# A change to a kernel

A Trainium2 kernel in Tile. Each change is traced through the code before it is run; then its result is given, and at the end why.

## The inputs

From the reference program:

~~~python
D_MODEL = 1024
BATCH = 1
SEQ = 2048
DEPTH = 1
HEAD_DIM = 64
N_Q_HEADS = 8
N_KV_HEADS = 2
Q_PER_KV = N_Q_HEADS // N_KV_HEADS
ATTN_WIDTH = N_Q_HEADS * HEAD_DIM
KV_WIDTH = N_KV_HEADS * HEAD_DIM
WINDOW = 128
ATTN_BLOCK = 128
ROPE_THETA = 10000.0
SSM_HEADS = 8
SSM_HEAD_DIM = 64
SSM_WIDTH = SSM_HEADS * SSM_HEAD_DIM
SSM_GROUPS = 2
HEADS_PER_GROUP = SSM_HEADS // SSM_GROUPS
D_STATE = 128
CONV_WIDTH = 4
CHUNK = 128
CONV_CH = SSM_WIDTH + 2 * SSM_GROUPS * D_STATE
MIX_WIDTH = ATTN_WIDTH + SSM_WIDTH
IN_PROJ = ATTN_WIDTH + 2 * KV_WIDTH + SSM_WIDTH + CONV_CH + SSM_HEADS
D_FF = -(-8 * D_MODEL // (3 * 256)) * 256
N_MOD = 6
EPS = 1e-6
kernel_name = "hymba_swa_sink_ssd_adaln_layer"
~~~

The reference program's inputs, by name, type and shape:

~~~text
x: float32 [1, 2048, 1024]
c: float32 [1, 1024]
positions: int32 [1, 2048]
w_ada: float32 [1, 1024, 6144]
b_ada: float32 [1, 6144]
norm1_w: float32 [1, 1024]
w_in: float32 [1, 1024, 2312]
conv_w: float32 [1, 4, 1024]
conv_b: float32 [1, 1024]
dt_bias: float32 [1, 8]
a_log: float32 [1, 8]
d_skip: float32 [1, 8]
attn_sinks: float32 [1, 8]
ssm_norm_w: float32 [1, 512]
w_out: float32 [1, 1024, 1024]
norm2_w: float32 [1, 1024]
w_gate_up: float32 [1, 1024, 5632]
w_down: float32 [1, 2816, 1024]
final_norm_w: float32 [1024]
~~~

## The kernel

This version passes the check below. Parts that the changes do not touch are left out, as marked.

~~~python
import math
from contextlib import ExitStack
import numpy as np
import concourse.bass as bass
import concourse.tile as tile
from concourse import mybir
from concourse.masks import make_identity
from concourse._compat import with_exitstack
F32 = mybir.dt.float32
F32R = mybir.dt.float32r
I32 = mybir.dt.int32
AF = mybir.ActivationFunctionType
ALU = mybir.AluOpType
P = 128
S = 2048
D = 1024
KT = D // P
T = 512
NB = S // T
NT = T // P
FF = 2816
NF = FF // P
G = 4
# ... lines 24 to 30 stand in the diff
TWO_PI_1 = 6.25
TWO_PI_2 = float((np.float32(2 * math.pi - 6.25).view(np.int32) & np.int32(-4096)).view(np.float32))
# ... lines 33 to 36 left out
def hymba_layer(ctx, tc, xT, crow, pos, wada, vecs, rows, wq, wkv, wz, wx, wo, wgu, wd4, wd2, outT):
    nc = tc.nc
    cst = ctx.enter_context(tc.tile_pool(name="cst", bufs=1))
    wt = ctx.enter_context(tc.tile_pool(name="wt", bufs=1))
    fw = ctx.enter_context(tc.tile_pool(name="fw", bufs=1))
    mixing, projecting = ExitStack(), ExitStack()
    sb = mixing.enter_context(tc.tile_pool(name="mix", bufs=1, side="right"))
    xp = projecting.enter_context(tc.tile_pool(name="mxp", bufs=1))
    ip = projecting.enter_context(tc.tile_pool(name="inp", bufs=1))
    pp = ctx.enter_context(tc.tile_pool(name="pp", bufs=1, space=bass.MemoryType.PSUM))
    dr = ctx.enter_context(tc.tile_pool(name="dr", bufs=1, space=bass.MemoryType.DRAM))
    def big(tag, bufs, dt=F32, pool=sb):
        return pool.tile([P, T], dt, name=tag, tag=tag, bufs=bufs)
    def pair(tag, bufs, dt=F32R, pool=sb):
        two = pool.tile([P, 2, T], dt, name=tag, tag=tag, bufs=bufs)
        return two[:, 0, :], two[:, 1, :]
    def bank(tag, bufs):
        return pp.tile([P, T], F32, name=tag, tag=tag, bufs=bufs)
    def dense():
        return bank("d", 4)
    def side_bank(i):
# ... lines 58 to 63 stand in the diff
        def m1(self):
            return small([P, 2 * P], "m1", self.n1, pool=self.pool)
        def m2(self):
# ... lines 67 to 79 stand in the diff
    nc.sync.dma_start(row, rows.broadcast_to([P, 32]))
    posi = const([P, S // P], "posi", I32, pool=ip)
# ... lines 82 to 86 left out
    ident = const([P, P], "ident", pool=cst)
    make_identity(nc, ident)
    ones = const([P, P], "ones", pool=cst)
# ... lines 90 to 113 left out
    def silu_c(i):
        cs, th = csil[:, i * T:(i + 1) * T], big("s", 3, pool=fw)
        nc.scalar.activation(th, cs, AF.Tanh, scale=0.5)
        nc.vector.scalar_tensor_tensor(cs, th, 1.0, cs, ALU.add, ALU.mult)
    mod = const([P, 48], "mod", pool=cst)
    part = const([P, 48], "part", pool=ip)
    def ada(i, m):
        w = m().rearrange("p h t -> p (h t)").bitcast(F32)
        nc.sync.dma_start(w, wada[i])
        nc.vector.tensor_tensor_reduce(w, w, csil, 0.5, b_ada[:, i:i + 1], ALU.mult, ALU.add, mod[:, i:i + 1])
    def ada_later(i):
        halves = [slice(0, T), slice(T, D)]
# ... lines 126 to 132 stand in the diff
            nc.vector.tensor_tensor_reduce(w, w, csil[:, hs], 0.5, src, ALU.mult, ALU.add, dst)
        yield
    dsh = const([P, 4], "dsh", pool=cst)
    scl1 = const([P, 8], "scl1", pool=ip)
    scl2 = const([P, 8], "scl2", pool=cst)
    sh1, gate1, sh2, gate2 = (mod[:, i * 8:(i + 1) * 8] for i in (0, 2, 3, 5))
    cos = const([P, S // P, HALF], "cos", pool=ip)
    sin = const([P, S // P, HALF], "sin", pool=ip)
    def rope_tables():
        posf = const([P, S // P], "posf", pool=ip)
        nc.vector.tensor_copy(posf, posi)
        ang = big("s", 3, pool=fw)
# ... lines 145 to 151 stand in the diff
            nc.vector.tensor_scalar(k, k, ROUND, turn, ALU.subtract, ALU.subtract)
            nc.vector.scalar_tensor_tensor(r, k, -TWO_PI_1, ang, ALU.mult, ALU.add)
            nc.vector.scalar_tensor_tensor(r, k, -TWO_PI_2, r, ALU.mult, ALU.add)
# ... lines 155 to 160 stand in the diff
        nc.vector.tensor_scalar(a.bitcast(I32), ms.bitcast(I32), 1, None, ALU.logical_shift_right)
        nc.vector.tensor_scalar(y.bitcast(I32), a.bitcast(I32), -1.0, float(0x5F3759DF), ALU.mult, ALU.add)
        if eng is nc.gpsimd:
            eng.tensor_scalar(xh, ms, -0.5, 0.0, ALU.mult, ALU.add)
            for _ in range(3):
                eng.tensor_tensor(a, y, y, ALU.mult)
                eng.tensor_tensor(b, a, xh, ALU.mult)
                eng.tensor_scalar(a, b, 1.0, 1.5, ALU.mult, ALU.add)
                eng.tensor_tensor(y, a, y, ALU.mult)
            return
        for _ in range(3):
# ... lines 172 to 174 left out
    def split(x, into):
        hi, lo = into
        nc.scalar.activation(hi, x, AF.Copy)
        split.last = nc.vector.tensor_tensor(lo, x, hi.bitcast(F32), ALU.subtract)
        return hi, lo
    split_d = {}
    def weight(src, n, key, store):
        two = wt.tile([P, 2, 528], F32R, name="w", tag="w", bufs=SPLIT)
        hi, lo = two[:, 0, :n], two[:, 1, :n]
        if key in split_d:
            nc.sync.dma_start(two[:, :, :n].bitcast(F32), split_d[key])
            return hi, lo
        raw = wt.tile([P, 528], F32, name="raw", tag="raw", bufs=RAW)
        nc.sync.dma_start(raw[:, :n], src)
        nc.scalar.activation(hi, raw[:, :n], AF.Copy)
# ... lines 190 to 197 stand in the diff
        mm3.last = nc.tensor.matmul(out, alo, bhi, start=False, stop=last)
    def square_into(acc, x, first, eng=nc.gpsimd, tmp=tmp):
        if first:
            nc.scalar.activation(acc, x, AF.Square)
        else:
            sq = tmp()[:, 0:x.shape[1]]
            nc.scalar.activation(sq, x, AF.Square)
            eng.tensor_tensor(acc, acc, sq, ALU.add)
    def rstd(acc, eng=nc.vector, st=None):
# ... lines 207 to 212 stand in the diff
        y = small([P, NT], "rstd", 5, pool=cst)[:, 0:n]
        rsqrt(y, ms, n, eng)
        return y
    def spread(y, eng=nc.vector, bc=None):
        dg, n = tmp(), y.shape[1]
        for t in range(n):
            spread.last = eng.tensor_scalar(dg[:, t * P:(t + 1) * P], ident, y[:, t:t + 1], 0.0, ALU.mult, ALU.add)
        bc = (norm_bank() if bc is None else bc)[:, 0:n * P]
        nc.tensor.matmul(bc, ones, dg[:, 0:n * P], start=True, stop=True)
        return bc
    def modulated(x, bc, scale, shift, into):
        h = tmp()
# ... lines 225 to 231 stand in the diff
        load_x.last = nc.sync.dma_start(x, xT[b, d])
        return x
    def halved(two):
        return two[:, 0, :], two[:, 1, :]
# ... lines 236 to 251 stand in the diff
    xs_d = [dr.tile([8, P, T], F32, name=f"xs{b}") for b in range(NB)]
    dt_of = {}
    def staged():
        return small([P, 256], "so", 4, pool=ip)
    def rope(dst, src, heads, gt):
        s4 = src.rearrange("p (h two j) -> p h two j", two=2, j=HALF)
        d4 = dst.rearrange("p (h two j) -> p h two j", two=2, j=HALF)
        tm = big("s", 3, pool=fw)[:, :heads * 64]
        t4 = tm.rearrange("p (h two j) -> p h two j", two=2, j=HALF)
        c = cos[:, gt, :].unsqueeze(1).broadcast_to([P, heads, HALF])
        s = sin[:, gt, :].unsqueeze(1).broadcast_to([P, heads, HALF])
        for i in range(2):
            nc.vector.tensor_tensor(d4[:, :, i, :], s4[:, :, i, :], c, ALU.mult)
# ... lines 265 to 276 stand in the diff
                    ts = slice(t * P, (t + 1) * P)
                    mm3(out, h[k][0][:, ts], h[k][1][:, ts], whi[:, cs], wlo[:, cs],
                        k == 0 and i % per == 0, k == KT - 1 and i % per == per - 1)
            if kp < KT // 2 - 1 and (per == 2 or kp % 2):
                yield
# ... lines 282 to 291 stand in the diff
                        ts = slice(t * P, (t + 1) * P)
                        for c in range(2):
                            cs = slice(e * 256, e * 256 + 256)
                            mm3(qb[t][:, c * 256:c * 256 + 256], h[k][0][:, ts], h[k][1][:, ts],
                                ws[c][0][:, cs], ws[c][1][:, cs], k == 0 and c == 0, k == KT - 1 and c == 1)
                yield
# ... lines 298 to 320 stand in the diff
            ps = dense()
# ... lines 322 to 328 stand in the diff
                    mm3(ps, whi[:, ws], wlo[:, ws], h[k][0], h[k][1], k == 0, k == KT - 1)
            cin = small([P, T + 3], "cin", 2, pool=ip)
            nc.gpsimd.tensor_copy(cin[:, 0:3], halo[:, c, :])
            nc.scalar.copy(cin[:, 3:T + 3], ps)
            nc.gpsimd.tensor_copy(halo[:, c, :], cin[:, T:T + 3])
            cv, th, o = big("s", 3, pool=fw), big("s", 3, pool=fw), big("sx", 2, pool=ip)
            nc.scalar.activation(cv, cin[:, 0:T], AF.Identity, scale=conv_w[:, c, 0:1], bias=conv_b[:, c:c + 1])
            nc.scalar.activation(th, cin[:, 1:1 + T], AF.Copy, scale=conv_w[:, c, 1:2])
            nc.vector.scalar_tensor_tensor(cv, ps, conv_w[:, c, 3:4], cv, ALU.mult, ALU.add)
            nc.vector.scalar_tensor_tensor(th, cin[:, 2:2 + T], conv_w[:, c, 2:3], th, ALU.mult, ALU.add)
# ... lines 339 to 353 stand in the diff
    carry = {"state": None}
    neg_a = const([P, 8], "neg_a")
    k_ring = const([P, 2, 2, 2, P], "k_ring", F32R)
    v_ring = const([P, 4 * 192 + 64], "v_ring", F32R)
    nc.gpsimd.memset(k_ring.bitcast(F32), 0.0)
    nc.gpsimd.memset(v_ring.bitcast(F32), 0.0)
    def steps(b):
        x32 = dt_of[b].rearrange("p t h -> p (t h)")
        scr = tmp()
        u, r, s2, po, av = (scr[:, i * NT * 8:(i + 1) * NT * 8] for i in range(5))
        dt, a = small([P, NT, 8], "dtv", 1), av.rearrange("p (t h) -> p t h", h=8)
        dtf, af = dt.rearrange("p t h -> p (t h)"), a.rearrange("p t h -> p (t h)")
        nc.vector.scalar_tensor_tensor(u, x32, -1.0, x32, ALU.mult, ALU.max)
        nc.scalar.activation(u, u, AF.Exp, scale=-1.0)
        nc.vector.tensor_scalar(r, u, 2.0, None, ALU.add)
        nc.vector.reciprocal(r, r)
        nc.vector.tensor_tensor(u, u, r, ALU.mult)
        nc.vector.tensor_tensor(s2, u, u, ALU.mult)
        nc.vector.tensor_scalar(po, s2, 1.0 / 17, None, ALU.mult)
        for n in (15, 13, 11, 9, 7, 5, 3):
            nc.vector.scalar_tensor_tensor(po, po, 1.0 / n, s2, ALU.add, ALU.mult)
        nc.vector.scalar_tensor_tensor(po, po, 1.0, u, ALU.add, ALU.mult)
        nc.vector.tensor_scalar(u, x32, 0.0, None, ALU.max)
        nc.vector.scalar_tensor_tensor(dtf, po, 2.0, u, ALU.mult, ALU.add)
        nc.vector.tensor_tensor(a, dt, neg_a.unsqueeze(1).broadcast_to([P, NT, 8]), ALU.mult)
        ahi = small([P, NT, 8], "ahi", 1, F32R)
        alo = small([P, NT, 8], "alo", 1)
        nc.vector.tensor_copy(ahi, a)
        nc.vector.tensor_tensor(alo, a, ahi.bitcast(F32), ALU.subtract)
        yield
        ps = bank("st", 1)
        nc.tensor.matmul(ps[:, 0:32], upper, af, start=True, stop=True)
        nc.tensor.matmul(ps[:, 32:64], later, af, start=True, stop=True)
        nc.tensor.matmul(ps[:, 64:96], ones, af, start=True, stop=True)
        ex = small([P, 3, NT, 8], "ex", 1)
        nc.scalar.activation(ex.rearrange("p k t h -> p (k t h)"), ps[:, 0:96], AF.Exp)
        return dt, ahi, alo, ex
# ... lines 391 to 394 left out
    def attentions(b, m):
        late = []
        def values_of(sms, slots, t):
            got = {}
            def turn(j):
                if j % 2 == 0:
                    got["pT"] = [m.m4().rearrange("p h t -> p (h t)").rearrange("p (b j k) -> p b j k", b=4, j=2)
                                 for _ in range(2)]
                transposed(sms[j], got["pT"], len(slots), j % 2)
            def sums(half):
                if half == 0:
# ... lines 406 to 420 stand in the diff
            nc.tensor.transpose(ps[:, 0:P], kv[:, 0:P], ident)
            for r in range(2):
                rs = slice(r * 64, (r + 1) * 64)
                nc.scalar.copy(k_ring[rs, 0, slot, r, :], ps[rs, 0:P])
                nc.vector.tensor_tensor(k_ring[rs, 1, slot, r, :], ps[rs, 0:P],
                                        k_ring[rs, 0, slot, r, :].bitcast(F32), ALU.subtract)
            ps = bank("at", 1)
# ... lines 428 to 432 left out
            nc.vector.scalar_tensor_tensor(qlo, ps, 0.125, qhi.bitcast(F32), ALU.mult, ALU.subtract)
            st = small([P, 4, 8], "ast", 1)
            yield
            sms = []
            for j in range(4):
                if held:
                    held[0](j)
# ... lines 440 to 445 stand in the diff
                    if j == 1:
                        yield
            load_values(kv, slot)
            if held:
                yield
            held = values_of(sms, slots, t)
        for j in range(4):
            held[0](j)
# ... lines 454 to 469 left out
        for i, slot in enumerate(slots):
# ... lines 471 to 493 left out
    def transposed(sm, pT, ns, at):
        ps = bank("at", 1)
# ... lines 496 to 498 left out
        ps = ps[:, :2 * P * ns].rearrange("p (b k) -> p b k", k=P)
        hi, lo = (pT[i][:, 0:2 * ns, at, :] for i in range(2))
        nc.scalar.activation(hi, ps, AF.Copy)
        nc.vector.tensor_tensor(lo, ps, hi.bitcast(F32), ALU.subtract)
    def values(out, pT, slots, half):
        po = bank("am", 1)[:, 0:2 * P]
        for s, slot in enumerate(slots):
            for r in range(2):
                b = 2 * s + r
                vhi, vlo = (v_ring[:, at:at + P] for at in (slot * 192 + r * 64, (2 + slot) * 192 + r * 64))
                phi, plo = (pT[i][:, b].rearrange("p j q -> p (j q)") for i in range(2))
# ... lines 510 to 516 stand in the diff
            hs, u = slice(4 * g, 4 * g + 4), m.m4()
            uhi, ulo = u[:, 0, :], u[:, 1, :]
# ... lines 519 to 532 left out
        def turned(y, o, ts):
            ps = bank("st", 1)
            for c in range(4):
                nc.tensor.transpose(ps[:, c * P:(c + 1) * P], y[:, c * P:(c + 1) * P], ident)
# ... lines 537 to 548 stand in the diff
            ps = bank("st", 1)
            for c in range(4):
                nc.tensor.transpose(ps[:, c * P:(c + 1) * P], x[c], ident)
            xdt, xsd, xdte = m.m2(), m.m2(), m.m2()
# ... lines 553 to 555 left out
            ps = bank("sm", 1)
# ... lines 557 to 575 left out
            if old is not None:
                y = m.m2()
                yo = bank("st", 1)
# ... lines 579 to 581 left out
                nc.vector.tensor_tensor(by_head(y), by_head(yo), bc64(ecs), ALU.mult)
                nc.gpsimd.tensor_tensor(y, y, xsd, ALU.add)
# ... lines 584 to 589 stand in the diff
                                 xdte[:, g * 256:(g + 1) * 256], start=True, stop=True)
            new = big("state", 2)
            if old is not None:
                nc.gpsimd.tensor_tensor(by_head(new), by_head(old), bc64(etot), ALU.mult)
                nc.vector.tensor_tensor(new, new, st, ALU.add)
            else:
                nc.vector.tensor_copy(new, st)
# ... lines 597 to 605 left out
            o = m.m2()
            for g in range(2):
# ... lines 608 to 613 stand in the diff
                gs = slice(g * 256, (g + 1) * 256)
                nc.scalar.activation(y[:, gs], y[:, gs], AF.Copy, scale=rs[:, g:g + 1])
            out = (y, o, ts)
            yield
# ... lines 618 to 655 stand in the diff
        flip[0] += 1
        eng = nc.vector if flip[0] % 2 else nc.gpsimd
        eng.tensor_tensor(lo, x, hi.bitcast(F32), ALU.subtract)
    def halves(x, eng):
        two = wt.tile([P, 2, 528], F32R, name="w", tag="w", bufs=SPLIT)
        hi, lo = two[:, 0, 0:T], two[:, 1, 0:T]
        nc.scalar.activation(hi, x, AF.Copy)
        eng.tensor_tensor(lo, x, hi.bitcast(F32), ALU.subtract)
# ... lines 664 to 668 left out
    def operands(s, ops, bp, bc):
# ... lines 670 to 672 left out
        for k in range(4):
# ... lines 674 to 682 left out
            for name, i, j in (("b11", 0, 0), ("b21", 1, 0), ("b22", 1, 1)):
                hi, lo = ops[name][k]
                nc.scalar.activation(hi, h[i, j], AF.Identity, bias=sh[i])
                nc.vector.scalar_tensor_tensor(lo, h[i, j], sh[i], hi.bitcast(F32), ALU.add, ALU.subtract)
            def keep(name, x):
                hi, lo = ops[name][k]
# ... lines 689 to 756 left out
    def down(b, dn, x_pool):
# ... lines 758 to 762 left out
        for g in range(6):
            n = G if g < 5 else NF - 5 * G
            act = []
            for i in range(n):
                a = tmp()
                nc.sync.dma_start(a, act_d[b // 2][g * G + i, b % 2])
                hi, lo = pair("a", 8, pool=dn)
# ... lines 770 to 772 left out
            def columns(c, ts, w, at, sq=None):
                ps = dense()[:, ts]
                for i in range(n):
                    wc = slice(at + i * P, at + (i + 1) * P)
                    hi, lo = act[i]
# ... lines 778 to 782 left out
            if g < 5:
                for c in range(KT):
                    if g == 0:
                        residual()
                    columns(c, slice(0, T), halves(load_w(wd4[g, c]), nc.gpsimd if c % 2 else nc.vector), 0)
                    if g == 0 and c in (0, 2):
                        norm_of_block_before(b)
                    yield
# ... lines 791 to 797 stand in the diff
                    bc = spread(y, bc=side_bank(3))
                    for d in range(KT):
                        x, o = x2[d][:, ts], tmp()[:, ts]
                        nc.vector.scalar_tensor_tensor(o, x, fw_[:, d:d + 1], bc, ALU.mult, ALU.mult)
                        (nc.scalar if b == NB - 1 and d % 2 else nc.sync).dma_start(outT[b, d][:, ts], o)
                    yield
                for part in range(parts):
                    ts = slice(part * T // parts, (part + 1) * T // parts)
# ... lines 806 to 808 left out
                    if parts > 1:
                        drain(final(ts))
                    else:
                        finish_of[b] = final(ts)
    def norm_of_block_before(b):
        if b - 1 in finish_of:
            with tc.issue_after(mm3.last.ins):
                next(finish_of[b - 1], None)
    def drain(side):
# ... lines 818 to 853 stand in the diff
    def rest_of_ada():
        for i in (*range(16, 24), *range(32, 40), *range(24, 32), *range(40, 48)):
            yield from ada_later(i)
            if i == 39:
                nc.vector.scalar_tensor_tensor(scl2, mod[:, 32:40], 1.0, n2w, ALU.add, ALU.mult)
# ... lines 859 to 873 stand in the diff
            while sides and next(sides[0], sides) is sides:
                sides.pop(0)
    def beside(main, ratio):
        for i, _ in enumerate(main):
            yield i
            tick(ratio)
    def run(main, ratio):
        drain(beside(main, ratio))
    def finish(last):
        while last in sides:
            if next(sides[0], sides) is sides:
                sides.pop(0)
    def both(*gens):
        live = list(gens)
        while live:
            for g in list(live):
                if next(g, g) is g:
                    live.remove(g)
                else:
                    yield
    stepping = {}
# ... lines 895 to 925 stand in the diff
        run(convolved(1, h), MIX)
        run(gated(1, h), MIX)
        mix1 = both(attentions(1, common), ssds(1, stepping[1], extra))
        sides.append(mix1)
        h = nxt
# ... lines 931 to 961 stand in the diff
        for f in range(NF):
            yield from quad(s, f, ops, banks(f))
    with tc.tile_pool(name="b0", bufs=1, reuse_waits="tile") as bp:
        ops = {}
        drain(operands(0, ops, bp, bcs))
        drain(beside(quads(0, ops, lambda f: [dense() for _ in range(4)]), RATIO_UP))
        finish(sides[-1] if sides else None)
    mixing.close()
# ... lines 970 to 976 stand in the diff
            if not sides:
                break
    with tc.tile_pool(name="b1", bufs=1, reuse_waits="tile") as bp:
        ops = {}
        sides.append(operands(1, ops, bp, [spread(y_of[2 + j], bc=side_bank(j)) for j in range(2)]))
        last = sides[-1]
        drain(beside(rest, 0.25))
        finish(last)
        for i, _ in enumerate(quads(1, ops, lambda f: [side_bank(i) if f % 2 else dense() for i in range(4)])):
            if i in (0, 2):
                norm_of_block_before(2)
    drain(down(2, dn, dn))
    x3 = ctx.enter_context(tc.tile_pool(name="x3", bufs=1, reuse_waits="tile"))
    drain(down(3, dn, x3))
_OUTS = [((1, S, D), "float32")]
def _layout(x, c, positions, w_ada, b_ada, norm1_w, w_in, conv_w, conv_b, dt_bias, a_log, d_skip, attn_sinks,
# ... lines 993 to 1015 left out
    wo = w_out[0]
# ... lines 1017 to 1030 left out
def kernel(**inputs):
# ... lines 1032 to 1037 left out
    got = r.results[0]["out_0_dram"]
    return np.ascontiguousarray(got.transpose(0, 3, 1, 2)).reshape(1, S, D)
~~~

## The check

Each version is built for the chip and then run in the instruction-level simulator with its race detector on. The run must end, and the outputs must be finite and agree with the reference within bounds. A version can fail by a data race, a semaphore race, a deadlock, NaN or inf, wrong values, a read of memory that it has not written, or a refusal by the build. The simulator fills memory that was never written with NaN and refuses most reads of bytes that still belong to an earlier tile. Tile gives a tile its slot at its first write; tiles of one tag take their slots in the order in which the code first writes them, while other ready work may be reordered; a deadlock over slots is found when the kernel is built.

## Change 1, to the kernel above

~~~diff
--- before.py
+++ after.py
@@ -24,7 +24,7 @@
 EPS = 1e-6
 NEG = -1e30
 RAW, SPLIT = 5, 6
-TMP, M1, M2, M4 = 9, 3, 8, 4
+TMP, M1, M2, M4 = 8, 3, 8, 4
 MIX, RATIO_UP = 1.1, 0.6
 HALF = 32
 ROPE_THETA = 10000.0
@@ -58,6 +58,8 @@
         return bank(("am", "at", "sm", "st")[i], 1)
     def tmp():
         return big("t", TMP, pool=fw)
+    def sums():
+        return big("acc", 1, pool=fw)
     class tiles:
         def __init__(self, pool, n1, n2, n4):
             self.pool, self.n1, self.n2, self.n4 = pool, n1, n2, n4
@@ -67,13 +69,13 @@
             return big("m2", self.n2, pool=self.pool)
         def m4(self):
             return self.pool.tile([P, 2, T], F32R, name="m4", tag="m4", bufs=self.n4)
-    common, extra = tiles(sb, M1, M2, M4), tiles(xp, 3, 10, 4)
+    common, extra = tiles(sb, M1, M2, M4), tiles(xp, 3, 9, 4)
     def norm_bank():
         return dense()
     def small(shape, name, bufs=2, dt=F32, pool=sb):
         return pool.tile(shape, dt, name=name, tag=name, bufs=bufs)
-    def const(shape, name, dt=F32, pool=sb):
-        return pool.tile(shape, dt, name=name, tag=name, bufs=1)
+    def const(shape, name, dt=F32, pool=sb, bufs=1):
+        return pool.tile(shape, dt, name=name, tag=name, bufs=bufs)
     vec = const([P, 116], "vec", pool=cst)
     nc.sync.dma_start(vec, vecs)
     row = const([P, 32], "row")
@@ -126,7 +128,7 @@
         ws = [big("aw", 2, pool=ip) for _ in halves]
         for w, hs in zip(ws, halves):
             nc.sync.dma_start(w, wada[i, :, hs])
-        for _ in range(3):
+        for _ in range(4):
             yield
         m, pt = mod[:, i:i + 1], part[:, i:i + 1]
         for w, hs, src, dst in zip(ws, halves, (b_ada[:, i:i + 1], pt), (pt, m)):
@@ -145,7 +147,7 @@
         ang3 = ang.rearrange("p (t j) -> p t j", j=HALF)
         nc.vector.tensor_tensor(ang3, posf.unsqueeze(2).broadcast_to([P, S // P, HALF]),
                                 invf.unsqueeze(1).broadcast_to([P, S // P, HALF]), ALU.mult)
-        for dst, turn in ((sin, 0.0), (cos, 0.25)):
+        def one(dst, turn):
             k, r = big("s", 3, pool=fw), big("s", 3, pool=fw)
             nc.vector.tensor_scalar(k, ang, 1.0 / (2 * math.pi), turn, ALU.mult, ALU.add)
             nc.vector.tensor_scalar(k, k, ROUND, None, ALU.add)
@@ -155,6 +157,10 @@
             nc.vector.scalar_tensor_tensor(r, k, -TWO_PI_3, r, ALU.mult, ALU.add)
             nc.vector.tensor_scalar(r, r, PI_IN, -PI_IN, ALU.min, ALU.max)
             nc.scalar.activation(dst.rearrange("p t j -> p (t j)"), r, AF.Sin)
+        one(sin, 0.0)
+        yield
+        one(cos, 0.25)
+        yield
     def rsqrt(y, ms, n, eng=nc.vector, tag="rsq", pool=cst):
         scr = small([P, 3, n], tag, 1, pool=pool)
         a, b, xh = (scr[:, i, :] for i in range(3))
@@ -190,8 +196,52 @@
         nc.gpsimd.tensor_tensor(lo, raw[:, :n], hi.bitcast(F32), ALU.subtract)
         if store:
             split_d[key] = dr.tile([P, 2, n], F32, name="w_" + "_".join(str(k) for k in key))
-            nc.sync.dma_start(split_d[key], two[:, :, :n].bitcast(F32))
+            put(split_d[key], two[:, :, :n].bitcast(F32), 3)
         return hi, lo
+    pending, mixer_phase = [], [True]
+    def put(dst, src, ticks):
+        if mixer_phase[0]:
+            pending.append([ticks, lambda: nc.sync.dma_start(dst, src)])
+        else:
+            nc.sync.dma_start(dst, src)
+    def plan():
+        def query(b):
+            for i in range(8):
+                c, kp = (i % 2, i // 2) if b == 0 else (i // 4, i % 4)
+                yield wq[c][kp], 512, (f"q{c}", kp), b == 1
+        def key_value(b):
+            for i in range(8):
+                yield wkv[i % 4], 528, ("kv", i % 4), b == 1 and i > 3
+        def conv_gate(b):
+            for c in range(8):
+                for half in range(2):
+                    yield wx[c, half], T, ("x", c, half), b == 0
+            for i in range(8):
+                yield wz[i // 4][i % 4], 512, (f"z{i // 4}", i % 4), b == 0
+        def output(b):
+            for c in range(8):
+                for half in range(2):
+                    yield wo[c, half], T, ("o", c, half), b == 0
+        for b in range(3):
+            yield from query(b)
+            yield from key_value(b)
+            yield from conv_gate(b)
+        yield from output(0)
+        yield from query(3)
+        yield from key_value(3)
+        yield from output(1)
+        yield from conv_gate(3)
+    planned, ahead = plan(), []
+    def fetch(n):
+        for _ in range(n):
+            spec = next(planned, None)
+            if spec is not None:
+                ahead.append(weight(*spec))
+    def take_w(n=1):
+        fetch(n - len(ahead))
+        got = [ahead.pop(0) for _ in range(n)]
+        fetch(SPLIT - n - len(ahead))
+        return got
     def mm3(out, ahi, alo, bhi, blo, first, last):
         nc.tensor.matmul(out, ahi, bhi, start=first, stop=False)
         nc.tensor.matmul(out, ahi, blo, start=False, stop=False)
@@ -207,6 +257,8 @@
         st, n = norm_bank() if st is None else st, acc.shape[1] // P
         for t in range(n):
             nc.tensor.matmul(st[:, 2 * t:2 * t + 2], acc[:, t * P:(t + 1) * P], ones[:, 0:2], start=True, stop=True)
+        return root_of(st, n, eng)
+    def root_of(st, n, eng=nc.vector):
         ms = small([P, NT], "ms", 1, pool=cst)[:, 0:n]
         nc.vector.tensor_scalar(ms, st[:, 0:2 * n].rearrange("p (t k) -> p t k", k=2)[:, :, 0], 1.0 / D, EPS,
                                 ALU.mult, ALU.add)
@@ -225,7 +277,7 @@
         nc.vector.scalar_tensor_tensor(h, x, scale, bc, ALU.mult, ALU.mult)
         hi, lo = into
         nc.scalar.activation(hi, h, AF.Identity, bias=shift)
-        nc.vector.scalar_tensor_tensor(lo, h, shift, hi.bitcast(F32), ALU.add, ALU.subtract)
+        modulated.last = nc.vector.scalar_tensor_tensor(lo, h, shift, hi.bitcast(F32), ALU.add, ALU.subtract)
         return hi, lo
     def load_x(b, d):
         x = tmp()
@@ -236,16 +288,28 @@
     def operand():
         return pair("hl", 12, pool=ip)
     def norm1(b, h):
-        acc = tmp()
+        acc, xs = sums(), []
         for d in range(KT):
-            square_into(acc, load_x(b, d), d == 0)
-        yield
+            xs.append(load_x(b, d))
+            yield
+            if d:
+                square_into(acc, xs[d - 1], d == 1)
+        square_into(acc, xs[-1], False)
+        for _ in range(3):
+            yield
         y = rstd(acc)
-        yield
-        bc = spread(y)
+        for _ in range(4):
+            yield
+        bc, ps = const([P, T], "bc", pool=ip, bufs=1), spread(y)
+        nc.scalar.copy(bc, ps)
+        xs = [load_x(b, 0), load_x(b, 1)]
+        yield
+        yield
         for d in range(KT):
-            h.append(modulated(load_x(b, d), bc, scl1[:, d:d + 1], sh1[:, d:d + 1], operand()))
-        yield
+            if d + 2 < KT:
+                xs.append(load_x(b, d + 2))
+            h.append(modulated(xs[d], bc, scl1[:, d:d + 1], sh1[:, d:d + 1], operand()))
+            yield
     q_d = [dr.tile([P, T], F32, name=f"q{t}") for t in range(S // P)]
     z_d = [dr.tile([P, T], F32, name=f"z{t}") for t in range(S // P)]
     kv_d = [dr.tile([P, 2 * P], F32, name=f"kv{t}") for t in range(S // P)]
@@ -265,12 +329,12 @@
             nc.vector.tensor_tensor(t4[:, :, i, :], s4[:, :, 1 - i, :], s, ALU.mult)
         for i, op in ((0, ALU.subtract), (1, ALU.add)):
             nc.gpsimd.tensor_tensor(d4[:, :, i, :], d4[:, :, i, :], t4[:, :, i, :], op)
-    def tokens(b, h, name, srcs, n, toks):
+    def tokens(h, n, toks):
         per = 2 if n == 256 else 1
         banks = [dense() for _ in range(len(toks) // per)]
         plan = [(i, t, banks[i // per][:, i % per * n:i % per * n + n]) for i, t in enumerate(toks)]
         for kp in range(KT // 2):
-            whi, wlo = weight(srcs[kp], 2 * n, (name, kp), b == (0 if name[0] == "z" else 1) and toks[-1] == NT - 1)
+            (whi, wlo), = take_w()
             for e in range(2):
                 k, cs = 2 * kp + e, slice(e * n, (e + 1) * n)
                 for i, t, out in plan:
@@ -282,10 +346,9 @@
         return [(t, out) for _, t, out in plan]
     def queries(b, h):
         if b == 0:
-            qb = [dense() for _ in range(NT)]
+            qb = [side_bank(2), side_bank(3), dense(), dense()]
             for kp in range(KT // 2):
-                ws = first_ws[kp] if kp < len(first_ws) else [weight(wq[c][kp], 512, (f"q{c}", kp), False)
-                                                              for c in range(2)]
+                ws = take_w(2)
                 for e in range(2):
                     k = 2 * kp + e
                     for t in range(NT):
@@ -298,23 +361,23 @@
             for t, ps in enumerate(qb):
                 q = extra.m2()
                 rope(q, ps, 8, t)
-                nc.sync.dma_start(q_d[t], q)
+                put(q_d[t], q, 1)
             return
         for part in range(2):
-            for t, ps in (yield from tokens(b, h, f"q{part}", wq[part], 256, range(NT))):
+            for t, ps in (yield from tokens(h, 256, range(NT))):
                 q = staged()
                 rope(q, ps, 4, b * NT + t)
-                nc.sync.dma_start(q_d[b * NT + t][:, part * 256:part * 256 + 256], q)
+                put(q_d[b * NT + t][:, part * 256:part * 256 + 256], q, 1)
             yield
     def keys_values(b, h):
         dt_of[b] = small([P, NT, 8], "dt", 3)
         for half in range(2):
-            for t, ps in (yield from tokens(b, h, "kv", wkv, 264, (2 * half, 2 * half + 1))):
+            for t, ps in (yield from tokens(h, 264, (2 * half, 2 * half + 1))):
                 kv = staged()
                 rope(kv[:, 0:P], ps[:, 0:P], 2, b * NT + t)
                 nc.scalar.copy(kv[:, P:2 * P], ps[:, P:2 * P])
                 nc.vector.tensor_tensor(dt_of[b][:, t, :], ps[:, 2 * P:2 * P + 8], dt_bias, ALU.add)
-                nc.sync.dma_start(kv_d[b * NT + t], kv)
+                put(kv_d[b * NT + t], kv, 1)
             yield
     def convolved(b, h):
         for c in range(8):
@@ -322,7 +385,7 @@
             for half in range(2):
                 if half:
                     yield
-                whi, wlo = weight(wx[c, half], T, ("x", c, half), b == 0)
+                (whi, wlo), = take_w()
                 for i in range(4):
                     k = 4 * half + i
                     ws = slice(i * P, (i + 1) * P)
@@ -339,15 +402,15 @@
             nc.gpsimd.tensor_tensor(cv, cv, th, ALU.add)
             nc.scalar.activation(th, cv, AF.Tanh)
             nc.vector.scalar_tensor_tensor(o, th, 1.0, cv, ALU.add, ALU.mult)
-            nc.sync.dma_start(xs_d[b][c], o)
+            put(xs_d[b][c], o, 2)
             yield
     def gated(b, h):
         for part in range(2):
-            for t, ps in (yield from tokens(b, h, f"z{part}", wz[part], 256, range(NT))):
+            for t, ps in (yield from tokens(h, 256, range(NT))):
                 z, th = staged(), big("s", 3, pool=fw)[:, 0:256]
                 nc.scalar.activation(th, ps, AF.Tanh, scale=0.5)
                 nc.vector.scalar_tensor_tensor(z, th, 1.0, ps, ALU.add, ALU.mult)
-                nc.sync.dma_start(z_d[b * NT + t][:, part * 256:part * 256 + 256], z)
+                put(z_d[b * NT + t][:, part * 256:part * 256 + 256], z, 1)
             yield
     spill = [dr.tile([8, P, T], F32, name=f"mix{b}") for b in range(NB)]
     mid = [dr.tile([8, P, T], F32, name=f"mid{b}") for b in range(NB)]
@@ -406,15 +469,19 @@
                     got["out"] = m.m2()
                 values(got["out"], got["pT"], slots, half)
                 if half:
-                    nc.sync.dma_start(spill[b][0:4, :, t * P:(t + 1) * P].rearrange("c p t -> p c t"),
-                                      got["out"].rearrange("p (c t) -> p c t", c=4))
+                    put(spill[b][0:4, :, t * P:(t + 1) * P].rearrange("c p t -> p c t"),
+                        got["out"].rearrange("p (c t) -> p c t", c=4), 2)
             return turn, sums
-        held = None
+        def load(t):
+            q, kv = m.m2(), m.m1()
+            nc.sync.dma_start(kv, kv_d[b * NT + t])
+            nc.sync.dma_start(q, q_d[b * NT + t])
+            return q, kv
+        held, nxt = None, load(0)
+        yield
+        yield
         for t in range(NT):
-            gt = b * NT + t
-            q, kv = m.m2(), m.m1()
-            nc.sync.dma_start(kv, kv_d[gt])
-            nc.sync.dma_start(q, q_d[gt])
+            gt, (q, kv) = b * NT + t, nxt
             slot = gt % 2
             slots = [slot] if gt == 0 else [1 - slot, slot]
             ps = bank("am", 1)
@@ -440,6 +507,8 @@
                 sms.append(scores(m, st, qhi, qlo, slots, j))
                 if j == 3:
                     probabilities(st, sms, slots)
+                if j == 2 and t + 1 < NT:
+                    nxt = load(t + 1)
                 yield
                 if held and j % 2:
                     held[1](j // 2)
@@ -510,7 +579,18 @@
                 mm3(po, vhi, vlo, phi, plo, b == 0, b == 2 * len(slots) - 1)
         nc.scalar.copy(out[:, half * 2 * P:(half + 1) * 2 * P], po)
     def ssds(b, stepping, m):
+        def load_xs(t):
+            xl = m.m4().bitcast(F32).rearrange("p h t -> p (h t)").rearrange("p (c t) -> p c t", c=8)
+            nc.sync.dma_start(xl, xs_d[b][:, :, t * P:(t + 1) * P].rearrange("c p t -> p c t"))
+            return xl
+        def load_z(t):
+            z = m.m2()
+            nc.sync.dma_start(z, z_d[b * NT + t])
+            return z
         dt, ahi, alo, ex = yield from stepping
+        next_xs, next_z = load_xs(0), load_z(0)
+        yield
+        yield
         ub = upper.unsqueeze(1).broadcast_to([P, 4, P])
         dst, out = spill[b], None
         def factors(t, g):
@@ -537,12 +617,10 @@
             o3 = o.rearrange("p (c t) -> p c t", c=4)
             for c in range(4):
                 nc.scalar.activation(o3[:, c, :], ps[:, c * P:(c + 1) * P], AF.Copy, scale=snw[:, c:c + 1])
-            nc.sync.dma_start(dst[4:8, :, ts].rearrange("c p t -> p c t"), o3)
+            put(dst[4:8, :, ts].rearrange("c p t -> p c t"), o3, 2)
         for t in range(NT):
             ts = slice(t * P, (t + 1) * P)
-            xl, z = m.m4().bitcast(F32).rearrange("p h t -> p (h t)").rearrange("p (c t) -> p c t", c=8), m.m2()
-            nc.sync.dma_start(xl, xs_d[b][:, :, ts].rearrange("c p t -> p c t"))
-            nc.sync.dma_start(z, z_d[b * NT + t])
+            xl, z = next_xs, next_z
             x = [xl[:, c, :] for c in range(8)]
             ecs, edte, etot = (ex[:, i, t, :] for i in range(3))
             u = factors(t, 0)
@@ -584,6 +662,8 @@
             else:
                 y = xsd
             yield
+            if t + 1 < NT:
+                next_xs = load_xs(t + 1)
             st = bank("st", 1)
             for g in range(2):
                 nc.tensor.matmul(st[:, g * 256:(g + 1) * 256], btok[:, g * P:(g + 1) * P],
@@ -608,6 +688,8 @@
                 nc.scalar.activation(o[:, g * 256:(g + 1) * 256], y[:, g * 256:(g + 1) * 256], AF.Square,
                                      accum_out=ss[:, g:g + 1])
             nc.vector.tensor_scalar(ss, ss, 1.0 / 256, EPS, ALU.mult, ALU.add)
+            if t + 1 < NT:
+                next_z = load_z(t + 1)
             rs = small([P, 2], "rs", 2)
             rsqrt(rs, ss, 2, nc.gpsimd, "rss", sb)
             for g in range(2):
@@ -618,38 +700,37 @@
         yield
         turned(*out)
         yield
-    def out_proj(b, y_of, into, bank_of, norm=None):
-        mix = []
+    def mixed(b, c, into):
+        m = tmp()
+        nc.sync.dma_start(m, spill[b][c])
+        return split(m, into)
+    def out_proj(b, y_of, mix, bank_of, weights, norm):
+        acc = sums()
         for c in range(KT):
-            m = tmp()
-            nc.sync.dma_start(m, spill[b][c])
-            mix.append(split(m, into(c)))
-            if c % 4 == 3:
-                yield
-        acc = tmp()
-        for c in range(KT):
-            ps = bank_of(c)
+            ps, x = bank_of(c), tmp()
+            nc.sync.dma_start(x, xT[b, c])
             for half in range(2):
                 if half:
                     yield
-                whi, wlo = weight(wo[c, half], T, ("o", c, half), b == 0)
+                whi, wlo = weights(c, half)
                 for i in range(4):
                     k = 4 * half + i
                     ws = slice(i * P, (i + 1) * P)
                     mm3(ps, whi[:, ws], wlo[:, ws], mix[k][0], mix[k][1], k == 0, k == KT - 1)
-            x = tmp()
-            nc.sync.dma_start(x, xT[b, c])
             nc.vector.scalar_tensor_tensor(x, ps, gate1[:, c:c + 1], x, ALU.mult, ALU.add)
-            nc.sync.dma_start(mid[b][c], x)
+            put(mid[b][c], x, 1)
             square_into(acc, x, c == 0)
             yield
-        def root():
-            y_of[b] = rstd(acc, st=norm and norm())
-        if norm is None:
-            pending.append([4, root])
-        else:
-            root()
-        yield
+        norm(lambda bank: y_of.__setitem__(b, rstd(acc, st=bank)))
+    def out_proj_later(b, y_of, pool):
+        mix = []
+        for c in range(KT):
+            mix.append(mixed(b, c, pair("mo", 8, pool=pool)))
+            if c % 4 == 3:
+                yield
+        yield from out_proj(b, y_of, mix, lambda c: side_bank(c % 2),
+                            lambda c, half: weight(wo[c, half], T, ("o", c, half), False),
+                            lambda root: root(side_bank(2)))
     act_d = [dr.tile([NF, 2, P, T], F32, name=f"act{s}") for s in range(2)]
     flip = [0]
     def lower(lo, x, hi):
@@ -791,7 +872,7 @@
             else:
                 ws = [halves(load_w(wd2[c]), nc.gpsimd if c % 2 else nc.vector) for c in range(4)]
                 parts = 2 if b == NB - 1 else 1
-                acc = tmp()
+                acc = sums()
                 def final(ts):
                     y = rstd(acc[:, ts], st=side_bank(2))
                     yield
@@ -818,36 +899,42 @@
         for _ in side:
             pass
     def first_norm():
-        accs, h, x0, ws = [tmp(), tmp()], [], [], []
+        accs, h, x0, tables = [tmp(), tmp()], [], [], rope_tables()
+        next(tables)
+        for i in range(2):
+            silu_c(i)
         for d in range(KT):
             x = extra.m2()
             x0.append(x)
-            last_load = nc.sync.dma_start(x, xT[0, d])
-        for d in range(2):
-            ada(8 + d, common.m4)
-            ada(d, extra.m4)
+            nc.sync.dma_start(x, xT[0, d])
         for d in range(KT):
             square_into(accs[d % 2], x0[d], d < 2, nc.vector)
         acc = accs[0]
         nc.vector.tensor_tensor(acc, acc, accs[1], ALU.add)
         st = side_bank(0)
-        y = rstd(acc, st=st)
+        for t in range(NT):
+            nc.tensor.matmul(st[:, 2 * t:2 * t + 2], acc[:, t * P:(t + 1) * P], ones[:, 0:2], start=True, stop=True)
+        next(tables)
+        ada(8, common.m4)
+        ada(0, extra.m4)
+        fetch(2)
+        y = root_of(st, NT)
         bc = spread(y, bc=side_bank(1))
+        ada(9, common.m4)
         for d in range(KT):
             nc.vector.scalar_tensor_tensor(scl1[:, d:d + 1], mod[:, 8 + d:9 + d], 1.0, n1w[:, d:d + 1],
                                            ALU.add, ALU.mult)
             h.append(modulated(x0[d], bc, scl1[:, d:d + 1], sh1[:, d:d + 1], operand()))
+            if d + 1 < KT:
+                ada(1 + d, extra.m4)
             if d + 2 < KT:
                 ada(10 + d, common.m4)
-                ada(2 + d, extra.m4)
-            if d % 2 == 0 and d < 6:
-                ws.append([weight(wq[c][d // 2], 512, (f"q{c}", d // 2), False) for c in range(2)])
-        return h, last_load, ws
+            if d in (1, 3):
+                fetch(2)
+        return h
     with tc.manual_schedule(engines={mybir.EngineType.PE, mybir.EngineType.DVE, mybir.EngineType.SP}):
-        for i in range(2):
-            silu_c(i)
-        h, last_load, first_ws = first_norm()
-        rope_tables()
+        h = first_norm()
+        first_done = mm3.last = modulated.last
     nc.scalar.activation(neg_a, a_log, AF.Exp)
     nc.vector.tensor_scalar(neg_a, neg_a, -1.0, None, ALU.mult)
     nc.vector.tensor_scalar(vec[:, 72:112], vec[:, 72:112], 0.5, None, ALU.mult)
@@ -859,15 +946,16 @@
             if i == 31:
                 nc.vector.tensor_tensor(dsh, sh2[:, 4:8], sh2[:, 0:4], ALU.subtract)
         nc.vector.tensor_scalar(gate2, gate2, 0.5, None, ALU.mult)
-    y_of, sides, due, pending, ada_rest = {}, [], [0.0], [], []
+    y_of, sides, due, background = {}, [], [0.0], []
     def tick(ratio):
         for entry in list(pending):
             entry[0] -= 1
             if entry[0] == 0:
                 pending.remove(entry)
                 entry[1]()
-        if ada_rest:
-            next(ada_rest[0], None)
+        for g in list(background):
+            if next(g, g) is g:
+                background.remove(g)
         due[0] += ratio
         while due[0] >= 1.0:
             due[0] -= 1.0
@@ -895,31 +983,32 @@
     def prepared(b):
         stepping[b] = steps(b)
         next(stepping[b])
-    def norm_ahead(b, at):
+    def norm_ahead(b):
         h = []
-        g = norm1(b, h)
-        next(g)
-        pending.extend([[n, lambda: next(g)] for n in at])
+        background.append(norm1(b, h))
         return h
-    def take(g, n):
-        for _ in range(n):
-            next(g)
-    with tc.manual_schedule(engines={mybir.EngineType.PE}):
-        run(queries(0, h), 0)
-        with tc.issue_after(last_load.ins):
-            nxt = norm_ahead(1, (17, 21))
-        rest = rest_of_ada()
-        ada_rest.append(rest)
-        run(keys_values(0, h), 0)
-        prepared(0)
+    def loads(b, mix, turns, into):
+        for cs in turns:
+            for c in cs:
+                mix.append(mixed(b, c, into(c)))
+            yield
+    def out_now(b, mix):
+        yield from out_proj(b, y_of, mix, lambda c: dense(), lambda c, half: take_w()[0],
+                            lambda root: pending.append([4, lambda: root(dense())]))
+    with tc.manual_schedule(engines={mybir.EngineType.PE, mybir.EngineType.SP}):
+        with tc.issue_after(first_done.ins):
+            run(queries(0, h), 0)
+            nxt = norm_ahead(1)
+            background.append(rest_of_ada())
+            run(keys_values(0, h), 0)
+            prepared(0)
         att = attentions(0, common)
         sides.append(att)
         run(convolved(0, h), 0.5)
         run(gated(0, h), 0.5)
         sides[:] = [both(att, ssds(0, stepping[0], extra))]
         mix0 = sides[0]
-        h = nxt
-        nxt = norm_ahead(2, (16, 22))
+        h, nxt = nxt, norm_ahead(2)
         run(queries(1, h), MIX)
         run(keys_values(1, h), MIX)
         prepared(1)
@@ -931,31 +1020,32 @@
         run(queries(2, h), MIX)
         run(keys_values(2, h), MIX)
         prepared(2)
-        nxt = norm_ahead(3, (16, 22))
+        nxt = norm_ahead(3)
         run(convolved(2, h), MIX)
         finish(mix0)
-        out = out_proj(0, y_of, lambda c: operand(), lambda c: dense())
-        g = gated(2, h)
-        take(g, 4)
-        for _ in range(4):
-            tick(MIX)
-        take(out, 2)
-        run(g, MIX)
-        run(out, MIX)
+        mix = []
+        background.append(loads(0, mix, [[0], [1], [2], [3], [], [4, 5], [6, 7]], lambda c: operand()))
+        run(gated(2, h), MIX)
+        run(out_now(0, mix), MIX)
         h = nxt
-        run(queries(3, h), MIX)
-        out = out_proj(1, y_of, lambda c: operand() if c % 2 else halved(extra.m4()), lambda c: dense())
         finish(mix1)
-        sides.append(attentions(2, common))
-        take(out, 2)
+        mix, att = [], attentions(2, common)
+        background.append(loads(1, mix, [[], [0], [1], [2], [3], [4], [5], [6], [7]],
+                                lambda c: operand() if c % 2 else halved(extra.m4())))
+        run(queries(3, h), 0)
+        sides.append(att)
         run(keys_values(3, h), 0.5)
         prepared(3)
-        run(out, 0.5)
+        run(out_now(1, mix), 0.5)
         run(convolved(3, h), 0.5)
         bcs = [spread(y_of[b], bc=side_bank(2 + b)) for b in range(2)]
         run(gated(3, h), 0.5)
-        drain(rest)
-        finish(sides[0] if sides else None)
+        while background or pending:
+            tick(0)
+        finish(att)
+        while pending:
+            tick(0)
+    mixer_phase[0] = False
     sides.extend([attentions(3, common), ssds(2, stepping[2], common), ssds(3, stepping[3], common)])
     projecting.close()
     def quads(s, ops, banks):
@@ -970,7 +1060,7 @@
     dn = ctx.enter_context(tc.tile_pool(name="dn", bufs=1, side="right", reuse_waits="tile"))
     with tc.tile_pool(name="op", bufs=1, reuse_waits="tile") as op:
         for b in (2, 3):
-            sides.append(out_proj(b, y_of, lambda c: pair("mo", 8, pool=op), lambda c: side_bank(c % 2), lambda: side_bank(2)))
+            sides.append(out_proj_later(b, y_of, op))
         drain(beside(down(0, dn, dn), 0.36))
         rest = down(1, dn, dn)
         for _ in beside(rest, 0.8):
~~~

### Trace

1. Hunks in order.
- TMP goes 9 to 8. New tag `acc` with 1 buffer in `fw` (`sums()`).
- `extra` m2 goes 10 to 9. `const` gains `bufs`.
- `ada_later` waits 4 turns. `rope_tables` becomes a generator.
- `put` defers stores through `pending`. `plan`/`fetch`/`take_w` prefetch tag `w` (6 slots).
- `rstd` is split into `root_of`. `norm1` runs in the background with `acc` and a new `bc` in `ip`.
- `tokens`, `queries`, `keys_values`, `convolved` and `gated` use `take_w` and `put`. `queries(0)` takes banks `sm` and `st`.
- Attention and SSD prefetch q, kv, xs and z.
- `out_proj` takes ready operands and uses `sums()`. `out_proj_later` is new and roots in `side_bank(2)`.
- `down` changes `acc = tmp()` to `acc = sums()`.
- `first_norm` is reordered, SP joins the second manual schedule, and the phase list is rewritten.

2. Space. `fw` loses one 2 KiB t tile and gains one 2 KiB `acc`. `xp` loses one 2 KiB m2, and `ip`, in the same projecting stack, gains the 2 KiB `bc`. The sum is unchanged.

3. Does the plan order match the takes? For b=0 the plan gives q0,q1 for kp 0, and `take_w(2)` takes them as a pair. Then come 8 kv, 16 x and 8 z. For b=1 and 2, query is c-major, as `part` is. After block 2 comes output(0), where `out_now(0, mix)` runs. Then query(3), key_value(3), output(1), conv_gate(3), matching `queries(3)`, `keys_values(3)`, `out_now(1)`, `convolved(3)`, `gated(3)`. The orders agree.

4. Can a `w` slot be reloaded on SP ahead of its own deferred store? Item j is fetched at take j-5, and its slot goes to j+6 at take j+1. The slowest ticks are in `keys_values`, two takes per yield. For kv(1), i=4 is fetched at the last q take. The ticks are the queries end, after kv1, and after kv3, so the store issues before kv4 is taken. i=5 is fetched at kv0 and stored at the tick after kv5; its slot is asked for at kv6. i=7 is fetched at kv2 and stored at the tick ending the phase; its slot is asked for at take x0. All come in time. In x, z and o there is one tick per take, so 3 ticks fit in a lead of 5.

5. Is `split_d[key]` read before its deferred store? The nearest reuse is output(0) to output(1), with 16 items between. The store is 3 ticks late. Closed.

6. Staging tiles. `so` has 4 slots. `tokens` produces 4 and the next yield ticks them out. `sx` has 2: o(c) is stored at the tick inside c+1, before o(c+1) is written.

7. DRAM reads after late puts. `loads(0)` reads spill c=0..3 at ticks 1 to 4. Attention(0) had about 12 turns by the end of `gated(0)` and shares about 50 more turns with SSD 0, so its last put is long issued. The SSD rows 4..7 are read at ticks 6 and 7, after a 2-tick put. `loads(1)` starts at tick 2, and `tick` handles `pending` before `background`, so a 2-tick put comes first. `while background or pending` flushes before the phase flag drops.

8. `finish(mix1)` has no ticks, so the last SSD `o` tile in extra m2 stays unstored. At most one such tile is held while z, xdt, xsd, xdte, y and o are live, in 9 slots. That is tight. Lines 557-575 and 597-605 are left out, so this is not decided.

9. `acc` with one buffer in the mixer. norm1(3) finishes its sum after about 11 ticks of `convolved(2)` (16 yields). `out_now(0)` first writes `acc` after `gated(2)`, and its root is traced 4 ticks after its end. `out_now(1)` comes after `queries(3)` and `keys_values(3)`. No overlap here.

10. `acc` in the tail. `finish(sides[-1])` empties `sides`, then `out_proj_later(2)` and `(3)` are appended, and `down(0)` runs beside them at 0.36. Turns of out 2: #1 and #2 load operands, #3 is c=0 half 0, and #4 writes `square_into(acc, x, c == 0)`, the first write of tile A. Column c is squared at turn 4+2c, so c=7 falls at #18. `norm(...)`, which reads A, falls at #19.

11. `down(0)` yields 8 times in each of g=0..4, so 40 ticks give 14.4 turns. At g=5 A has its squares through c=5 and is unread. There `acc = sums()` makes tile B, same tag, one slot. B's first write comes at the first column of g=5, so it waits until A is released, after #19. Lines 806-808 are left out; with one yield per column the whole of `down(0)` is about 48 ticks, or 17.3 turns. B's writes therefore precede #18 and #19 in code.

12. Is waiting harmless, since other ready work may move ahead? Follow the readers. `finish_of[0] = final(ts)` is first advanced in `down(1)` at g=0, c=0: `norm_of_block_before(b)` stands before that column's `yield`, so before its first tick. It traces `rstd(acc[:, ts], st=side_bank(2))`, whose matmul writes a new `sm` tile and reads B. Out 2 reaches #18 and #19 only in the following ticks at 0.8. Its `root(side_bank(2))` writes a later `sm` tile and reads A.

13. Tiles of one tag are first written in code order. The `sm` tile of A's root waits for the `sm` tile of B's root. That one waits for B's sums, and B waits for A's slot. A's slot waits for A's root. This is a cycle. Before the change both sums came from the 9-slot `t` tag and could be live together.

14. Does a different carry in `due` rescue it? A carry below one turn moves #19 by at most three ticks of `down(0)`, and about 53 are needed. Even with A's root ahead, if the hidden lines of `down` use `square_into`, each column's `sq = tmp()` for c=1..7 is held by an add into blocked B. That is 7 of 8 `t` slots, while out 2 needs `x` and `sq` at once for c=7. That path tends to the same stop.

15. Weighing. Prefetch order, deferred stores and DRAM reads close by count. The m2 pressure in `finish(mix1)` is possible only. The single `acc` slot shared by `out_proj_later(2)` and `down(0)` gives a slot cycle, which the build would find before any value exists. What stays uncertain is the yield count in the hidden lines of `down`. The forecast is a deadlock over slots.

Verdict before the run: it deadlocks (chance of passing: 30 in 100).

### Result

The version deadlocked.

~~~text
DeadlockException: Deadlock detected!
Tile dtv_4521 (needed by I-4538, InstTensorScalarPtr from kernel.py::440) is waiting for a slot of tag 'dtv' (without tag= or offset=, a tile's tag is its name) of pool 'mix' (bufs=1); all of that tag's slots are held by dtv_2723.
Tile cin_7899 (needed by I-7900, InstTensorCopy from kernel.py::394) is waiting for a slot of tag 'cin' (without tag= or offset=, a tile's tag is its name) of pool 'inp' (bufs=2); all of that tag's slots are held by cin_7726, cin_7797.
Tile hl_5723 (needed by I-5726, InstActivation from kernel.py::183) is waiting for a slot of tag 'hl' (without tag= or offset=, a tile's tag is its name) of pool 'inp' (bufs=12); all of that tag's slots are held by hl_5296, hl_5341, hl_5346, hl_5404, hl_5409, hl_5478, hl_5483, hl_5560, hl_5635, hl_5640, hl_5645, hl_5718.
If the tiles on a line above must be live at the same time, raise bufs= for their tag or give some of them another tag.
  line 1126, in kernel: build(nc, arrays)
  line 1119, in build: with tile.TileContext(nc, schedule_with_timeline_sim=True) as tc:
~~~

## Trying a fix

The `hl` line is the root; PE is in code order, so the `dtv` and `cin` lines likely follow. In `run(gated(2, h), MIX)`, one-operand turns of `norm1(3)` interleave with `loads(0)`. The twelve holders are six operands of each; hl_5723, written by `split`, is mix operand 6. `out_proj` needs all eight before finishing a column; the norm's six stay until block 3 uses them afterwards. The change's yield after every `modulated` set this off. A repair must order all eight mix operands before block 3's operands. Delaying that norm eight ticks does so; more buffers cost space. Trace steps 10 to 13 give the same kind of slip: `down` and `out_proj_later` share one `acc` slot, so `down` takes `tmp()` again.

~~~diff
--- before.py
+++ after.py
@@ -288,5 +288,7 @@
     def operand():
         return pair("hl", 12, pool=ip)
-    def norm1(b, h):
+    def norm1(b, h, wait):
+        for _ in range(wait):
+            yield
         acc, xs = sums(), []
         for d in range(KT):
@@ -873,5 +875,5 @@
                 ws = [halves(load_w(wd2[c]), nc.gpsimd if c % 2 else nc.vector) for c in range(4)]
                 parts = 2 if b == NB - 1 else 1
-                acc = sums()
+                acc = tmp()
                 def final(ts):
                     y = rstd(acc[:, ts], st=side_bank(2))
@@ -984,7 +986,7 @@
         stepping[b] = steps(b)
         next(stepping[b])
-    def norm_ahead(b):
+    def norm_ahead(b, wait=0):
         h = []
-        background.append(norm1(b, h))
+        background.append(norm1(b, h, wait))
         return h
     def loads(b, mix, turns, into):
@@ -1021,5 +1023,5 @@
         run(keys_values(2, h), MIX)
         prepared(2)
-        nxt = norm_ahead(3)
+        nxt = norm_ahead(3, 8)
         run(convolved(2, h), MIX)
         finish(mix0)
~~~

The first operand of block 3 moves to turn 26, tick 2 of `out_now(0)`, after all eight mix operands; the last comes at tick 9. The norm's root falls at tick 4 of `gated(2)`, before `out_now` writes `acc`. Four operands then wait for mix slots, holding four of eight `t` tiles beside `scr`, which leaves three. In the tail, `down` again draws its sum from `t`. Space is unchanged. In-order SP and left-out lines remain the risk. Chance of passing: 68 in 100.

The patched version passed the check.

The run bears out the `hl` cause: the patch cures that fault, though the patched version was not run on a chip. "must order all eight mix operands ... before block 3's operands" is too strong: with `h` released, four norm operands may stand among them, since 8 + 4 = 12. The yield after every `modulated` did not by itself set the fault off: without it all eight norm operands would be written at tick 2 of `gated(2)`, after one mix operand, and the mix would still run short of slots. What set it off is that the norm's operands now start at that tick, while `loads(0)` spreads the mix operands up to tick 7. The `acc` hunk rests on left-out lines of `down` and was not tested alone. Given up are the norm's eight-tick lead and `down`'s use of `sums()`.

## Why change 1 failed

The rule that decides the case: slots of one tag go in code order, so a consumer that stands first in PE's manual order must get its whole set before a later consumer's tiles fill the tag. The slots come from the message and the order from the code. Before the change, `take(out, 2)` made all eight mix operands ahead of block 3's norm operands.

On a chip. The build stops while the instructions are being ordered, so no program exists and nothing reaches a chip.

The trace in hindsight. The outcome was reached by a wrong cause. Steps 10 to 14 decided the forecast through `acc` in the tail, which the message does not name. That cycle leans on the left-out lines of `down`, and no run tested it alone: the patched version removes it by giving `down` a `tmp()` again. Step 7 worked out the very ticks of `loads(0)`, but looked only at DRAM order and never counted `hl` against the norm running beside it. Step 8's doubt about extra m2 is not borne out: the patched version leaves those slots and `finish(mix1)` as they were, and passes.

To carry over. When a change moves two producers that share a slot tag against each other, list their first writes in code order and check that the consumer standing first in the fixed engine order can get its whole set before the later consumer's tiles fill the tag.
